# A change to a kernel

A Trainium2 kernel in raw Bass. Each change is traced through the code before it is run; then its result is given, and at the end why.

## The inputs

From the reference program:

~~~python
D_MODEL = 1024
BATCH = 1
SEQ = 1024
DEPTH = 4
DEC_BATCH = 8
DEC_SEQ = 1
PAST_LEN = 1024
PAGE_SIZE = 128
N_MIXERS = 3
N_LAYERS_A = (DEPTH + 2) // 3
N_LAYERS_B = (DEPTH + 1) // 3
N_LAYERS_C = DEPTH // 3
NORM_EPS = 1e-6
LN_EPS = 1e-5
A_EXPAND = 2
D_A = A_EXPAND * D_MODEL
CHUNK = 128
A_GROUPS = 4
HEAD_DIM = 64
N_HEADS = D_MODEL // HEAD_DIM
N_KV_HEADS = N_HEADS // 8
Q_PER_KV = N_HEADS // N_KV_HEADS
WINDOW = 128
ROPE_THETA = 10000.0
D_RNN = D_MODEL
C_BLOCKS = 4
C_BLOCK_W = D_RNN // C_BLOCKS
CONV_W = 4
LRU_C = 8.0
kernel_name = 'hybrid_gmlp_swa_rglru_decode_step'
~~~

The reference program's inputs, by name, type and shape:

~~~text
x_prompt: float32 [1, 1024, 1024]
x_sample: float32 [8, 1, 1024]
cache_b_k: float32 [1, 8, 128, 2, 64]
cache_b_v: float32 [1, 8, 128, 2, 64]
state_c_conv: float32 [1, 8, 3, 1024]
state_c_h: float32 [1, 8, 1024]
norm_pre: float32 [4, 1024]
norm_post: float32 [4, 1024]
a_w_in: float32 [2, 1024, 6144]
a_ln_g: float32 [2, 2048]
a_ln_b: float32 [2, 2048]
a_w_s: float32 [2, 4, 128, 128]
a_b_s: float32 [2, 4, 128]
a_w_out: float32 [2, 2048, 1024]
b_w_in: float32 [1, 1024, 2304]
b_sinks: float32 [1, 16]
b_w_out: float32 [1, 1024, 1024]
c_w_in: float32 [1, 1024, 2048]
c_conv_w: float32 [1, 4, 1024]
c_conv_b: float32 [1, 1024]
c_w_a: float32 [1, 4, 256, 256]
c_b_a: float32 [1, 1024]
c_w_x: float32 [1, 4, 256, 256]
c_b_x: float32 [1, 1024]
c_lam: float32 [1, 1024]
c_w_out: float32 [1, 1024, 1024]
~~~

## The kernel

This version passes the check below. Parts that the changes do not touch are left out, as marked.

~~~python
from contextlib import ExitStack
import numpy as np
import concourse.bass as bass
from concourse import mybir
F32 = mybir.dt.float32
F32R = mybir.dt.float32r
ALU = mybir.AluOpType
ACT = mybir.ActivationFunctionType
AX = mybir.AxisListType
P = 128
D = 1024
KT = D // P
T = 1024
NS = 8
NT = T + NS
CH = 3
CW = NT // CH
TILE = NT * 4
DA = 2048
MA = DA // P
NH, HD, NKV = 16, 64, 2
WIN = 128
NBLK = T // WIN
CONV = 4
NEG = -1e30
# ... lines 26 to 33 stand in the diff
    def __init__(self):
        self.unit = 0
        self.result = 0
    def take(self, units, results):
        at = self.unit, self.result
        self.unit += units
        self.result += results
        return at
class Signal:
    def __init__(self, sem, base):
        self.sem, self.base = sem, base
    def at(self, n):
        return self.sem, n + self.base
PER_LAYER = {
# ... lines 48 to 55 stand in the diff
    "g_act": (MA, 0, KT), "vout": (16, 0, 0),
}
def build(nc, io):
    with ExitStack() as ctx:
        def sem(name):
# ... lines 61 to 64 left out
        R_AT = [X_AT + KT * TILE, X_AT + KT * TILE + MA * TILE]
        S_AT = R_AT[1] + MA * TILE
        END = nc.sbuf_usable_end
        def at(name, offset, shape, dtype=F32):
            size = 4
            for n in shape[1:]:
                size *= n
            assert offset + size <= END, (name, offset + size - END)
            return nc.alloc_sbuf_tensor_at(name, shape, dtype, offset=offset)
# ... lines 74 to 85 left out
        rx = keep("rx", [P, NT])
        sq_at = small[0]
        sqt = keep("sqt", [P, NT])
        ssq = keep("ssq", [P, NT])
        vt = at("vt", sq_at, [P, NBLK, P])
        ident = keep("ident", [P, P])
        ones = keep("ones", [P, P])
# ... lines 93 to 97 left out
        cvec = keep("cvec", [P, 8, KT])
        eps = keep("eps", [P, 2])
        a_at = small[0]
        v_new = keep("v_new", [P, MA, NS])
        bs_at = small[0]
# ... lines 103 to 108 stand in the diff
        result = sem("result")
        evac = [sem("evac0"), sem("evac1")]
        consts = sem("consts")
        setup = sem("setup")
        x_in = [[sem(f"x_in{c}_{g}") for g in range(n)] for c, n in enumerate(X_PARTS)]
        x_saved = sem("x_saved")
        x_own = [sem(f"x_own{c}") for c in range(CH)]
# ... lines 116 to 120 left out
        layers = []
        shared = {}
        for i, kind in enumerate("abca"):
            L = Layer()
            L.i, L.kind, L.j = i, kind, i // 3
            hreg = [0, 1, 0, 1][i]
            H_AT, O_AT = R_AT[hreg], R_AT[1 - hreg]
            n = f"l{i}_"
            def s(name, i=i, kind=kind):
                if name not in shared:
# ... lines 131 to 136 stand in the diff
            L.sq_used, L.ssq_mm, L.root = s("sq_used"), s("ssq_mm"), s("root")
            L.x_saved, L.x_back = Signal(x_saved, 16 * CH * (i - 1)), s("x_back")
            L.saved = io["xt"] if i == 0 else io["x_save"]
            L.in_done, L.act_done = s("in_done"), s("act_done")
            L.y_hi_done, L.y_lo_done = s("y_hi_done"), s("y_lo_done")
            L.acc_done, L.ysq_done, L.yssq_done = s("acc_done"), s("ysq_done"), s("yssq_done")
            L.yssq_mm, L.yroot, L.x_new = s("yssq_mm"), s("yroot"), s("x_new")
            if kind == "a":
                L.u0, L.r0 = c.take(3 * MA + 2 * KT, 3 * MA + 2 * KT)
                L.v = at(n + "v", O_AT, [P, MA, NT])
                L.first = [L.v[:, j, :] for j in range(2)]
                L.y = L.v
                L.y_lo = at(n + "y_lo", O_AT, [P, MA, NT], F32R)
                L.y_hi = at(n + "y_hi", H_AT, [P, KT, NT], F32R)
                L.acc = at(n + "acc", H_AT + KT * TILE, [P, KT, NT])
                L.tmp = at(n + "tmp", X_AT, [P, 2, NT])
                L.ug = at(n + "ug", X_AT + 2 * TILE, [P, NT])
                L.vstage = at(n + "vstage", X_AT + 3 * TILE, [P, NT])
                L.mu = at(n + "mu", X_AT + 4 * TILE, [P, NT])
                L.rstd = at(n + "rstd", X_AT + 5 * TILE, [P, NT])
                L.vsum = at(n + "vsum", X_AT + 6 * TILE, [P, NT])
                L.wsr = at(n + "wsr", X_AT + 2 * TILE, [P, 4, P])
# ... lines 159 to 212 left out
            if kind == "c":
# ... lines 214 to 242 left out
                L.rt = at(n + "rt", o, [P, 2, NT]); o += 2 * TILE
                L.it = at(n + "it", o, [P, 2, NT]); o += 2 * TILE
                L.rc = [at(n + "rc0", o, [P, NT]), at(n + "rc1", a_at + TILE, [P, NT])]
                o += TILE
                L.hs = at(n + "hs", o, [P, NT]); o += TILE
                assert o <= X_AT + KT * TILE
# ... lines 249 to 251 left out
            L.u1 = c.unit
            layers.append(L)
        assert c.unit == N_UNITS
        final = sem("final")
        def psum_result(slot):
            return ps[:, 3 * slot:3 * slot + 3, 0:CW]
        def chunks(ap):
            return ap.rearrange("p (c n) -> p c n", c=CH)
        def tile_of(t, m):
            return t[:, m, :]
        def col_of(t, j, m):
# ... lines 263 to 279 stand in the diff
        def piece_unit(p):
            return 6 + p // 3
        def piece_tile(p):
            n, t = divmod(piece_unit(p) - 6, 4)
# ... lines 284 to 288 left out
        def _(sp):
            def weights(u):
                if u >= W_RING:
                    sp.wait_ge(result, results_at_end[u - W_RING])
# ... lines 293 to 295 left out
            def x_load(c, g):
                ks = slice(g * KT // X_PARTS[c], (g + 1) * KT // X_PARTS[c])
                sp.dma_start(x[:, ks, part(c)], io["xt"].rearrange("k p n -> p k n")[:, ks, part(c)]).then_inc(x_in[c][g], 16)
# ... lines 299 to 329 left out
            for L, prev in zip(layers, [None] + layers):
                while u < L.u1:
                    weights(u)
                    if u == L.u0 + 2 and prev is not None:
                        for c in range(CH):
                            sp.wait_ge(*prev.x_new.at(KT * c + KT))
                            sp.dma_start(io["x_save"].rearrange("k p n -> p k n")[:, :, part(c)], x[:, :, part(c)]
                                         ).then_inc(x_saved, 16)
                    if u == L.u0 + 3:
                        if prev is not None:
                            sp.wait_ge(*L.x_saved.at(16 * CH))
                        sp.wait_ge(*L.h_done.at(CH * KT))
                        sp.wait_ge(*L.sq_done.at(CH * KT))
                        layer_loads(L)
                    if L.kind == "c" and u == L.u1 - KT + 2:
                        sp.wait_ge(*L.y_lo_done.at(KT))
# ... lines 346 to 354 left out
                    if L.kind == "b" and u == L.u0 + 5:
                        sp.wait_ge(*L.k_rot.at(1))
                        sp.dma_start(io["kp"], L.kf[:, T - WIN:T]).then_inc(L.kout.sem, 16)
                        sp.dma_start(io["ks"][:, WIN - 1, :], L.kf[:, T:NT]).then_inc(L.kout.sem, 16)
                        sp.dma_start(io["ks"][:, 0:WIN - 1, :], io["kct"][:, 1:WIN, :]).then_inc(L.kout.sem, 16)
# ... lines 360 to 364 left out
                    if L.kind == "b" and u == L.u1 - KT + 2:
                        sp.wait_ge(*L.Hh.at(STEPS))
                        sp.wait_ge(*L.y_lo_done.at(1))
# ... lines 368 to 374 left out
            for c in range(CH):
                for g in range(2):
                    ks = slice(g * KT // 2, (g + 1) * KT // 2)
                    sp.wait_ge(*layers[-1].x_new.at(KT * c + (g + 1) * KT // 2))
                    sp.dma_start(io["y"].rearrange("k p n -> p k n")[:, ks, part(c)], x[:, ks, part(c)]).then_inc(final, 16)
            sp.wait_ge(final, 16 * 2 * CH)
# ... lines 381 to 396 left out
        def _(pe):
            def product(slot, w, hi, lo, ready=None, free=None, between=None):
                for k in range(KT):
                    if ready is not None:
                        pe.wait_ge(*ready(k))
                    for t, (wt, mv) in enumerate(((w_hi, hi), (w_hi, lo), (w_lo, hi))):
                        for ch in range(CH):
                            mm = nc.tensor.matmul(ps[:, 3 * slot + ch, 0:CW], wt[:, w, k, :],
                                                  mv[:, k, ch * CW:(ch + 1) * CW],
                                                  start=(k == 0 and t == 0), stop=(k == KT - 1 and t == 2))
                    if free is not None:
                        mm.then_inc(free, 1)
# ... lines 409 to 411 left out
            def unit(w, slot, u, r, hi, lo, ready=None, free=None, between=None):
                pe.wait_ge(w_lo_done, u + 1)
                if r >= 2:
                    pe.wait_ge(evac[slot], 3 * (r // 2))
                mm = product(slot, w, hi, lo, ready, free, between)
                if free is not None:
                    nc.tensor.drain().then_inc(result, 3)
                else:
                    mm.then_inc(result, 3)
            def piece_of(slot, u, ch, hi, lo):
                for k in range(KT):
                    for t, (wt, mv) in enumerate(((w_hi, hi), (w_hi, lo), (w_lo, hi))):
                        mm = nc.tensor.matmul(ps[:, 3 * slot + ch, 0:CW], wt[:, u % W_RING, k, :], mv[:, k, part(ch)],
                                              start=(k == 0 and t == 0), stop=(k == KT - 1 and t == 2))
                return mm
            def unit_by_parts(u, r, hi, lo):
                pe.wait_ge(w_lo_done, u + 1)
                for ch in range(CH):
                    pe.wait_ge(evac[r % 2], 3 * (r // 2) - 2 + ch)
                    piece_of(r % 2, u, ch, hi, lo).then_inc(result, 1)
            def units(n, u, r, hi, lo, ready=None):
                for j in range(n):
                    unit((u + j) % W_RING, (r + j) % 2, u + j, r + j, hi, lo, ready if j < 2 else None)
            def later_units(first, n, u, r, hi, lo):
                for j in range(2 * first, n):
                    unit((u + j) % W_RING, (r + j) % 2, u + j, r + j, hi, lo)
# ... lines 438 to 462 stand in the diff
                    for t, (wt, mv) in enumerate(((w_hi, L.h_hi), (w_lo, L.h_hi), (w_hi, L.h_lo))):
                        if t == 2:
                            pe.wait_ge(*L.h_done.at(KT * c + k + 1))
                        mm = nc.tensor.matmul(ps[:, 3 * j + c, 0:CW], wt[:, (u + j) % W_RING, k, :], mv[:, k, part(c)],
                                              start=(k == 0 and t == 0), stop=(k == KT - 1 and t == 2))
                    return mm
                def square_sum(k, c):
                    pe.wait_ge(*L.sq_done.at(KT * c + k + 1))
                    if k == 0:
                        if c == 1 and prev is not None:
# ... lines 473 to 485 stand in the diff
                            mm = products(0, k, 0)
# ... lines 487 to 498 stand in the diff
                            for j in range(2):
                                mm = products(j, k, c)
                                if k == KT - 1:
                                    mm.then_inc(result, 1)
# ... lines 503 to 505 left out
            def layer_a(L):
# ... lines 507 to 510 left out
                pe.wait_ge(*L.root.at(CH))
                u, r = u + MA, r + MA
                def turn(m):
                    pe.wait_ge(*L.vst.at(m + 1))
                    pe.wait_ge(*L.y_done.at(m)) if not (m == 0) else pe.wait_ge(*L.stat.at(2 * CH))
                    for b in range(NBLK):
                        mm = nc.tensor.transpose(ps[:, 6 + b // 4, (b % 4) * P:(b % 4 + 1) * P],
                                                 L.vstage[:, b * P:(b + 1) * P], ident[:, :])
                    mm.then_inc(L.vT.sem, 1)
                def mixing(m, g):
                    pe.wait_ge(*L.vt_done.at(m + 1))
                    for b in range(NBLK):
                        mm = nc.tensor.matmul(ps[:, 6 + b // 4, (b % 4) * P:(b % 4 + 1) * P], vt[:, b, :], L.ws[:, g, :],
                                              start=True, stop=True)
                    mm.then_inc(L.mix.sem, 1)
                def layer_sums(c):
# ... lines 527 to 530 left out
                    nc.tensor.matmul(ps[:, 6, 0:CW], ones[:, :], L.vsum[:, part(c)], start=True, stop=True).then_inc(L.stat_mm.sem, 1)
                    nc.tensor.matmul(ps[:, 7, 0:CW], ones[:, :], ssq[:, part(c)], start=True, stop=True).then_inc(L.stat_mm.sem, 1)
# ... lines 533 to 537 left out
                def body(m, g):
                    unit((2 * m + u) % W_RING, 0, 2 * m + u, r + 2 * m, L.h_hi, L.h_lo)
                    turn(m - 1)
                    unit((2 * m + u + 1) % W_RING, 1, 2 * m + u + 1, r + 1 + 2 * m, L.h_hi, L.h_lo,
                         free=L.h_free.sem if m == MA - 1 else None)
# ... lines 543 to 549 left out
                first = L.y_hi, Tiles([(L.y_lo, k) for k in range(KT)])
                unit(u % W_RING, 0, u, r, *first, lambda k: L.y_low.at(k + 1))
                unit((u + 1) % W_RING, 1, u + 1, r + 1, *first)
                turn(MA - 1)
                unit((u + 2) % W_RING, 0, u + 2, r + 2, *first)
                mixing(MA - 1, 3)
                unit((u + 3) % W_RING, 1, u + 3, r + 3, *first)
                later_units(2, KT, u, r, *first)
                u, r = u + KT, r + KT
# ... lines 559 to 565 stand in the diff
                def __getitem__(self, key):
                    a, k, c_ = key
                    t, m = self.places[k]
                    return t[a, m, c_]
            def layer_b(L):
                u, r = L.u0, L.r0
                pe.wait_ge(*L.vf_done.at(1))
                pe.wait_ge(*L.root.at(CH))
                for b in range(NBLK):
                    mm = nc.tensor.transpose(ps[:, 6 + b // 4, (b % 4) * P:(b % 4 + 1) * P],
                                             L.vf[:, b * P:(b + 1) * P], ident[:, :])
                mm.then_inc(L.v_tr.sem, 1)
# ... lines 578 to 581 left out
                def piece(p):
                    w, ch = u + piece_unit(p), p % 3
                    if ch == 0:
                        pe.wait_ge(w_lo_done, w + 1)
                    if p >= 2:
                        pe.wait_ge(*L.piece_read.at(p - 1))
                    else:
                        pe.wait_ge(evac[0], 3 * ((r + 6) // 2))
                    for k in range(KT):
                        for t, (wt, mv) in enumerate(((w_hi, L.h_hi), (w_hi, L.h_lo), (w_lo, L.h_hi))):
                            mm = nc.tensor.matmul(ps[:, p % 2, 0:CW], wt[:, w % W_RING, k, :], mv[:, k, part(ch)],
                                                  start=(k == 0 and t == 0), stop=(k == KT - 1 and t == 2))
                    mm.then_inc(result, 1)
                def scores(i):
# ... lines 596 to 598 left out
                    if i == 0:
                        pe.wait_ge(*L.kset.at(1))
                        pe.wait_ge(evac[0], 3 * ((r + 6) // 2))
                        pe.wait_ge(evac[1], 3 * ((r + 6) // 2))
                    else:
                        pe.wait_ge(*L.B.at(i))
                    for t in range(2):
                        for half in range(2):
                            rows = slice(HD * half, HD * half + HD)
                            mm = nc.tensor.matmul(ps[:, 2 + half, t * 2 * WIN:(t + 1) * 2 * WIN],
                                                  L.q[rows, 2 * qd + t, n * WIN:(n + 1) * WIN],
                                                  L.kd[rows, qd // 2, n * WIN:(n + 2) * WIN], start=True, stop=True)
                    mm.then_inc(L.S.sem, 1)
                def turns(i):
# ... lines 613 to 615 left out
                    for h in range(4):
                        for sb_ in range(2):
                            mm = nc.tensor.transpose(ps[:, 4 + sb_, h * P:(h + 1) * P],
                                                     L.sc[:, i % 2, h, sb_ * WIN:(sb_ + 1) * WIN], ident[:, :])
                    mm.then_inc(L.TP.sem, 1)
                def values(i):
# ... lines 622 to 628 left out
                    for sb_ in range(2):
                        for half in range(2):
                            mm = nc.tensor.matmul(ps[HD * half:HD * half + HD, 6, (i % 2) * 2 * WIN:(i % 2 + 1) * 2 * WIN],
# ... lines 632 to 634 left out
                    mm.then_inc(L.PV.sem, 1)
                def out_part(j, ch, ks):
                    w, slot = u + 18 + j, j % 2
                    for k in ks:
                        for t, (wt, mv) in enumerate(((w_hi, L.y_hi), (w_hi, L.y_lo), (w_lo, L.y_hi))):
                            mm = nc.tensor.matmul(ps[:, 3 * slot + ch, 0:CW], wt[:, w % W_RING, k, :], mv[:, k, ch * CW:(ch + 1) * CW],
                                                  start=(k == 0 and t == 0), stop=(k == KT - 1 and t == 2))
                    return mm
                def sample_scores():
                    pe.wait_ge(*L.zs.at(1))
                    for b in range(NS):
                        j, g = divmod(b, 4)
                        mm = nc.tensor.matmul(ps[32 * g:32 * g + 32, 7, j * (WIN + 1):(j + 1) * (WIN + 1)],
                                              L.qz[:, b, :], L.kc[:, b, :], start=True, stop=True)
                    mm.then_inc(L.ssS.sem, 1)
# ... lines 650 to 655 left out
                def sample_values():
# ... lines 657 to 660 left out
                    for b in range(NS):
                        j, g = divmod(b, 4)
                        mm = nc.tensor.matmul(ps[:, 7, o + b * NH:o + (b + 1) * NH], L.vc[:, b, :],
                                              L.pts[:, j, 32 * g:32 * g + NH], start=False, stop=(b == NS - 1))
                    mm.then_inc(L.ssO.sem, 1)
# ... lines 666 to 702 left out
                out_part(1, 0, range(KT))
                pe.wait_ge(*L.PC.at(STEPS))
                out_part(1, 1, range(KT))
                pe.wait_ge(*L.Lo.at(STEPS))
                pe.wait_ge(*L.y_lo_done.at(1))
# ... lines 708 to 714 stand in the diff
                def g_unit(m):
                    r_ = L.g_result(m)
                    u_ = u + KT + 3 * (m // 2) + 1 + m % 2
                    unit(u_ % W_RING, r_ % 2, u_, r_, L.h_hi, L.h_lo)
                def gate_unit(n):
# ... lines 720 to 723 left out
                    for q in range(4):
                        slot = (first + q) % 2
                        pe.wait_ge(evac[slot], 3 * ((first + q) // 2))
                        for i in range(2):
                            for t, (wt, mv) in enumerate(((w_hi, L.xc_hi[:, i]), (w_hi, L.xc_lo[i]), (w_lo, L.xc_hi[:, i]))):
                                for ch in range(CH):
                                    mm = nc.tensor.matmul(ps[:, 3 * slot + ch, 0:CW], wt[:, u_ % W_RING, 2 * q + i, :],
                                                          mv[:, ch * CW:(ch + 1) * CW],
                                                          start=(i == 0 and t == 0), stop=(i == 1 and t == 2))
                        mm.then_inc(result, 3)
                for n in range(4):
                    gate_unit(n)
# ... lines 736 to 742 stand in the diff
                if L.kind == "a":
                    layer_a(L)
                elif L.kind == "b":
                    layer_b(L)
                else:
                    layer_c(L)
            post(layers[-1], 2)
        @block.scalar
        def _(act):
# ... lines 752 to 756 left out
            act.dma_start(cvec[:], io["cvec"]).then_inc(consts, 16)
            def w_high(u):
                if u < N_UNITS:
                    act.wait_ge(w_loaded[u % W_RING], 16 * (u // W_RING + 1))
# ... lines 761 to 779 stand in the diff
                    nc.scalar.activation(rx[:, part(c)], sums, ACT.Ln, scale=1.0 / D, bias=eps[:, 0:1])
                    nc.scalar.drain()
                    nc.scalar.activation(rx[:, part(c)], rx[:, part(c)], ACT.Exp, scale=-0.5).then_inc(signal.sem, 1)
                def root_post(c):
                    act.wait_ge(*prev.yssq_mm.at(c + 1))
                    inverse_root(c, ps[:, 6, 0:CW], prev.yroot)
                def root_pre(c):
                    act.wait_ge(*L.ssq_mm.at(c + 1))
                    inverse_root(c, ps[:, 7 - c % 2, 0:CW], L.root)
                def tiles(c, ks):
                    for k in ks:
                        if prev is None:
                            act.wait_ge(x_in[c][k * X_PARTS[c] // KT], 16)
                        else:
                            act.wait_ge(*prev.x_new.at(KT * c + k + 1))
                        nc.scalar.activation(L.h_hi[:, k, part(c)], x[:, k, part(c)], ACT.Copy, scale=g_pre[:, L.i, k:k + 1]
                                             ).then_inc(L.hi_done.sem, 1)
# ... lines 797 to 803 stand in the diff
                    act.wait_ge(setup, 1)
                    w_high(0)
                    tiles(0, range(0, 2))
# ... lines 807 to 840 stand in the diff
                    tiles(2, range(6, KT))
                    root_pre(2)
                    w_high(L.u0 + 3)
            def x_back(L, tiles=range(KT)):
                for k in tiles:
                    act.dma_start(x[:, k, :], L.saved[k]).then_inc(L.x_back.sem, 16)
            def out_single(L, r):
                for m in range(LAST):
                    w_high(L.u1 - KT + m + 2)
                    act.wait_ge(result, 3 * (r + m + 1))
                    nc.scalar.activation(chunks(L.acc[:, m, :]), psum_result((r + m) % 2), ACT.Copy)
                    nc.scalar.drain().then_inc(evac[(r + m) % 2], 3)
                    act.wait_ge(*L.yssq_done.at(m)) if m else None
                    nc.scalar.activation(sqt[:], L.acc[:, m, :], ACT.Square).then_inc(L.ysq_done.sem, 1)
            def layer_a(L):
                def gelu_v(m, j):
# ... lines 857 to 861 left out
                    nc.scalar.activation(sqt[:], tile_of(L.v, m), ACT.Square).then_inc(L.vsq.sem, 1)
# ... lines 863 to 881 left out
                def read_sums(c):
                    act.wait_ge(*L.stat_mm.at(2 * c + 1))
                    nc.scalar.activation(L.mu[:, part(c)], ps[:, 6, 0:CW], ACT.Copy, scale=1.0 / DA).then_inc(L.stat.sem, 1)
                    act.wait_ge(*L.stat_mm.at(2 * c + 2))
                    nc.scalar.activation(L.rstd[:, part(c)], ps[:, 7, 0:CW], ACT.Copy, scale=1.0 / DA).then_inc(L.stat.sem, 1)
# ... lines 887 to 890 left out
                for c in range(CH):
# ... lines 892 to 894 left out
                    nc.scalar.activation(L.rstd[:, part(c)], L.rstd[:, part(c)], ACT.Exp, scale=-0.5).then_inc(L.rstd_done.sem, 1)
# ... lines 896 to 900 left out
                def high_part(m):
                    if m < KT:
                        act.wait_ge(*L.h_free.at(m + 1))
                    act.wait_ge(*L.y_done.at(m + 1))
                    early = KT <= m < KT + A_EARLY
                    nc.scalar.activation(L.y_hi_x[:, m - KT, :] if early else L.y_hi[:, m % KT, :], L.y[:, m, :], ACT.Copy
                                         ).then_inc(L.y_high.sem, 1)
# ... lines 908 to 917 left out
                def evacuate(m):
                    act.wait_ge(result, 3 * (r + m + 1))
                    nc.scalar.activation(chunks(L.acc[:, m, :]), psum_result(m % 2), ACT.Copy)
                    nc.scalar.drain().then_inc(evac[m % 2], 3)
# ... lines 922 to 930 left out
                act.wait_ge(result, 3 * (L.r0 + 3 * MA + KT))
# ... lines 932 to 936 left out
                for m in range(LAST):
                    w_high(L.u1 - KT + m + 2)
                    act.wait_ge(*L.acc_done.at(m + 1))
                    act.wait_ge(*L.yssq_done.at(m)) if m else None
                    nc.scalar.activation(sqt[:], L.acc[:, m, :], ACT.Square).then_inc(L.ysq_done.sem, 1)
                act.wait_ge(*L.vout.at(16))
            def layer_b(L):
                def swap(src):
                    for a in range(4):
                        b = a ^ 1
                        rows, other = slice(32 * a, 32 * a + 32), slice(32 * b, 32 * b + 32)
                        act.dma_start(L.sw[rows, :], src(other)).then_inc(L.sw_done.sem, 16)
# ... lines 949 to 985 left out
                def copies(i):
# ... lines 987 to 989 left out
                    nc.scalar.activation(L.pt[:, i % 2], ps[:, 4:6, :], ACT.Copy).then_inc(L.PC.sem, 1)
# ... lines 991 to 1013 left out
                nc.scalar.activation(L.y_hi[:, :, T:NT], L.ys[:], ACT.Copy).then_inc(L.ssH.sem, 1)
                highs(STEPS - 1)
                out_single(L, L.r0 + 2 * KT + 2)
            def layer_c(L):
# ... lines 1018 to 1021 left out
                def y_high(m):
                    act.wait_ge(*L.y_done.at(m + 1))
                    nc.scalar.activation(L.y_hi[:, m, :], L.it[:, m % 2, :], ACT.Copy).then_inc(L.y_hi_done.sem, 1)
# ... lines 1025 to 1029 left out
                def conv_high(n):
                    act.wait_ge(*L.conv_done.at(2 * n + 2))
                    for t in range(2):
                        nc.scalar.activation(L.xc_hi[:, t, :], L.xc[:, 2 * n + t, :], ACT.Copy).then_inc(L.xh.sem, 1)
                def gate(m, q, dst, vec):
                    res = L.gate_result(m, q)
                    act.wait_ge(result, 3 * (res + 1))
                    nc.scalar.activation(chunks(dst[:, m % 2, :]), psum_result(res % 2), ACT.Sigmoid, bias=cvec[:, vec, m:m + 1])
                    nc.scalar.drain().then_inc(evac[res % 2], 3)
# ... lines 1039 to 1047 left out
                def i_gate(m):
                    if m >= 2:
                        act.wait_ge(*L.y_lo_done.at(m - 1))
# ... lines 1051 to 1085 left out
                y_high(KT - 1)
                w_high(L.u0 + KT + 13)
                out_single(L, L.r0 + KT + 24)
            for L, prev in zip(layers, [None] + layers):
                cross(prev, L)
                (layer_a if L.kind == "a" else layer_b if L.kind == "b" else layer_c)(L)
            cross(layers[-1], None)
        @block.vector
        def _(dve):
            V = nc.vector
            V.memset(zero[:], 0.0)
            V.memset(ones[:], 1.0)
# ... lines 1098 to 1100 left out
            dve.wait_ge(gains, 16)
            def w_low(u):
                if u < N_UNITS:
                    dve.wait_ge(w_hi_done, u + 1)
                    V.tensor_tensor(w_lo[:, u % W_RING], w_raw[:, u % W_RING], w_hi[:, u % W_RING], ALU.subtract
# ... lines 1106 to 1119 stand in the diff
                        V.scalar_tensor_tensor(L.h_lo[:, k, part(c)], x[:, k, part(c)], g_pre[:, L.i, k:k + 1], L.h_hi[:, k, part(c)],
                                               ALU.mult, ALU.subtract).then_inc(L.h_done.sem, 1)
                def tiles(c, ks):
                    for k in ks:
                        if prev is not None:
                            if k == 0:
                                dve.wait_ge(*prev.yroot.at(c + 1))
                                dve.wait_ge(*prev.x_back.at(16 * (KT - A_EARLY if prev.kind == "a" else KT)))
                                if prev.kind == "a":
                                    dve.wait_ge(x_own[c], 16 * (prev.j + 1))
                            if k % 2 == 0:
                                acc = prev.acc[:, k:k + 2, part(c)]
                                V.tensor_tensor(acc, acc, rx[:, part(c)].rearrange("p (o n) -> p o n", o=1).to_broadcast([P, 2, CW]),
                                                ALU.mult)
                                V.drain()
                            V.scalar_tensor_tensor(x[:, k, part(c)], prev.acc[:, k, part(c)], g_post[:, prev.i, k:k + 1],
                                                   x[:, k, part(c)], ALU.mult, ALU.add).then_inc(prev.x_new.sem, 1)
                            if L is not None and k == 0:
                                V.drain()
                            if k:
                                low(c, k - 1)
                            if k == KT - 1:
                                V.drain()
                                low(c, k)
                        else:
                            low(c, k)
                def first_reads(c):
                    dve.wait_ge(*L.root.at(c + 1))
                    dve.wait_ge(result, pair_done(L.r0, 1, c))
                    for j in range(2):
                        V.tensor_tensor(L.first[j][:, part(c)], ps[:, 3 * j + c, 0:CW], rx[:, part(c)], ALU.mult).then_inc(evac[j], 1)
                if prev is None:
                    w_low(0)
                    tiles(0, range(0, 2))
# ... lines 1154 to 1183 stand in the diff
                tiles(2, range(KT))
                if L is not None:
                    first_reads(1)
                    first_reads(2)
                    w_low(L.u0 + 3)
                    V.drain()
            def add_up(total, part, first):
                if first:
                    V.tensor_copy(total[:], part)
                else:
                    V.tensor_tensor(total[:], total[:], part, ALU.add)
            def read(out, slot, r):
                dve.wait_ge(result, 3 * r)
                V.tensor_tensor(chunks(out), psum_result(slot), chunks(rx[:]), ALU.mult)
                V.drain().then_inc(evac[slot], 3)
            def yssq(L):
                for m in range(LAST):
                    w_low(L.u1 - KT + m + 2)
                    dve.wait_ge(*L.ysq_done.at(m + 1))
                    add_up(ssq, sqt[:], m == 0)
                    V.drain().then_inc(L.yssq_done.sem, 1)
            def layer_a(L):
# ... lines 1206 to 1263 left out
                for c in range(CH):
# ... lines 1265 to 1269 left out
                    V.tensor_scalar(L.rstd[:, part(c)], L.rstd[:, part(c)], 0.0, None, ALU.max).then_inc(L.var_done.sem, 1)
                read_g(0)
                w_low(L.u0 + MA + 3)
                dve.wait_ge(*L.rstd_done.at(CH))
                def low_part(m):
                    dve.wait_ge(*L.y_high.at(m + 1))
                    early = KT <= m < KT + A_EARLY
                    V.tensor_tensor(L.y_lo[:, m, :], L.y[:, m, :], L.y_hi_x[:, m - KT, :] if early else L.y_hi[:, m % KT, :],
                                    ALU.subtract).then_inc(L.y_low.sem, 1)
# ... lines 1279 to 1308 left out
                for m in range(LAST):
                    w_low(L.u1 - KT + m + 2)
                    dve.wait_ge(result, 3 * (r + m + 1))
                    V.tensor_tensor(chunks(L.acc[:, m, :]), psum_result(m % 2), chunks(L.acc[:, m, :]), ALU.add)
                    V.drain().then_inc(evac[m % 2], 3)
                    V.drain().then_inc(L.acc_done.sem, 1)
                    dve.wait_ge(*L.ysq_done.at(m + 1))
                    add_up(ssq, sqt[:], m == 0)
                    V.drain().then_inc(L.yssq_done.sem, 1)
            def layer_b(L):
# ... lines 1319 to 1360 left out
                def read_piece(p):
                    j, ch = piece_unit(p), p % 3
                    is_q, m = piece_tile(p)
                    dve.wait_ge(result, 3 * (r + 6) + p + 1)
# ... lines 1365 to 1368 left out
                    if ch == 2:
                        V.drain().then_inc(L.in_done.sem, 1)
                        V.drain().then_inc(evac[j % 2], 3)
# ... lines 1372 to 1398 left out
                def lows(i):
                    qd, n = divmod(i, NBLK)
                    dve.wait_ge(*L.Hh.at(i + 1))
                    V.tensor_tensor(L.y_lo[:, 2 * qd:2 * qd + 2, cols(n)], L.gate[:, 2 * qd:2 * qd + 2, cols(n)],
                                    L.y_hi[:, 2 * qd:2 * qd + 2, cols(n)], ALU.subtract).then_inc(L.Lo.sem, 1)
# ... lines 1404 to 1449 left out
                def sample_outputs():
                    dve.wait_ge(*L.ssO.at(1))
                    o = 2 * P + NH
                    for kv in range(2):
                        src = ps[HD * kv:HD * kv + HD, 7, o:o + P].rearrange("p (b k t r) -> p k r t b", b=NS, k=2, t=4)
# ... lines 1455 to 1496 left out
                V.tensor_tensor(L.y_lo[:, :, T:NT], L.ys[:], L.y_hi[:, :, T:NT], ALU.subtract).then_inc(L.y_lo_done.sem, 1)
                lows(STEPS - 1)
                yssq(L)
            def layer_c(L):
# ... lines 1501 to 1574 left out
                def low(m):
                    dve.wait_ge(*L.y_hi_done.at(m + 1))
                    V.tensor_tensor(L.y_lo[:, m, :], L.it[:, m % 2, :], L.y_hi[:, m, :], ALU.subtract)
                    V.drain().then_inc(L.y_lo_done.sem, 1)
# ... lines 1579 to 1658 left out
    for j, kind in ((0, "a"), (0, "b"), (0, "c"), (1, "a")):
# ... lines 1660 to 1726 left out
~~~

## The check

Each version is built for the chip and then run in the instruction-level simulator with its race detector on. The run must end, and the outputs must be finite and agree with the reference within bounds. A version can fail by a data race, a semaphore race, a deadlock, NaN or inf, wrong values, a read of memory that it has not written, or a refusal by the build. The simulator fills memory that was never written with NaN and refuses most reads of bytes that still belong to an earlier tile.

## Change 1, to the kernel above

~~~diff
--- before.py
+++ after.py
@@ -26,8 +26,8 @@
 W_RING = 3
 SCALE = HD ** -0.5
 A_EARLY = 3
-LAST = KT - 2
-SQ_RING = 6
+LAST = KT - 3
+SQ_RING = 15
 X_PARTS = (4, 2, 2)
 N_UNITS = (3 * MA + 2 * KT) * 2 + (2 * KT + 2 + KT) + (2 * KT + 4 + KT)
 class Counts:
@@ -48,8 +48,8 @@
     "hi_done": (CH * KT,) * 3, "h_done": (CH * KT,) * 3, "sq_done": (CH * KT,) * 3, "sq_used": (CH * (KT - 1),) * 3,
     "ssq_mm": (CH,) * 3, "root": (CH,) * 3,
     "x_back": (16 * (KT - A_EARLY), 16 * KT, 16 * KT), "in_done": (3 * MA, 2 * KT + 2, KT), "act_done": (MA, KT, 0),
-    "y_hi_done": (0, 0, KT), "y_lo_done": (0, 1, KT), "h_free": (KT, 0, 0), "y_high": (MA, 0, 0), "y_low": (MA, 0, 0), "acc_done": (LAST + 2 * CH, 0, 0), "ysq_done": (LAST + 2 * CH,) * 3,
-    "yssq_done": (LAST + CH,) * 3, "yssq_mm": (CH,) * 3, "yroot": (CH,) * 3, "x_new": (CH * KT,) * 3,
+    "y_hi_done": (0, 0, KT), "y_lo_done": (0, 1, KT), "h_free": (KT, 0, 0), "y_high": (MA, 0, 0), "y_low": (MA, 0, 0), "acc_done": (LAST + 3 * CH, 0, 0), "ysq_done": (LAST + 3 * CH,) * 3,
+    "yssq_done": (LAST + 2 * CH,) * 3, "yssq_mm": (CH,) * 3, "yroot": (CH,) * 3, "x_new": (CH * KT,) * 3,
     "ws_in": (64, 0, 0), "ws_done": (1, 0, 0), "vsq": (MA, 0, 0),
     "vsum_done": (2 * MA, 0, 0), "stat_mm": (2 * CH, 0, 0), "stat": (2 * CH, 0, 0), "var_done": (CH, 0, 0), "rstd_done": (CH, 0, 0), "vst": (MA, 0, 0), "vT": (MA, 0, 0),
     "vt_done": (MA, 0, 0), "mix": (MA, 0, 0), "y_done": (MA, 0, KT), "u_act": (MA, 0, 0),
@@ -103,6 +103,7 @@
         bs_bc = keep("bs_bc", [P, 4, P])
         corner = keep("corner", [P, 4])
         sq_ring = at("sq_ring", a_at + 4608, [P, CH, CW])
+        sq_own = at("sq_own", a_at + 2592, [P, CW])
         ps = ctx.enter_context(nc.psum_tensor("ps", [P, 8, 512], F32))
         w_loaded = [sem(f"w_loaded{j}") for j in range(W_RING)]
         w_hi_done, w_lo_done = sem("w_hi_done"), sem("w_lo_done")
@@ -131,6 +132,7 @@
                     shared[name] = sem(name)
                 before = sum(PER_LAYER[name]["abc".index(k)] for k in "abca"[:i]) if name in PER_LAYER else 0
                 return Signal(shared[name], before)
+            L.squares = at(n + "squares", O_AT + (0 if i and layers[-1].kind == "a" else KT * TILE), [P, 3, NT])
             L.h_hi = at(n + "h_hi", H_AT, [P, KT, NT], F32R)
             L.h_lo = at(n + "h_lo", H_AT + KT * TILE, [P, KT, NT], F32R)
             L.hi_done, L.h_done, L.sq_done = s("hi_done"), s("h_done"), s("sq_done")
@@ -263,17 +265,23 @@
             return t[:, j, m:m + 1]
         def part(c):
             return slice(c * CW, (c + 1) * CW)
-        def square_place(c, k):
+        def square_place(L, c, k):
             s_ = (KT * c + k) % SQ_RING
-            return sq_ring[:, s_, :] if s_ < CH else sqt[:, part(s_ - CH)]
+            if s_ < 9:
+                return L.squares[:, s_ // CH, part(s_ % CH)]
+            return sq_ring[:, s_ - 9, :] if s_ < 12 else sqt[:, part(s_ - 12)]
         results_at_end = []
         for L in layers:
             L.r1 = L.r0 + (L.u1 - L.u0 if L.kind != "c" else 2 * KT + 16 + KT)
             for u in range(L.u0, L.u1):
                 n = L.result_of(u) if L.kind == "c" else L.r0 + u - L.u0
-                results_at_end.append(3 * n + 3 if u not in (L.u0, L.u1 - 2) else 3 * n + 5)
+                results_at_end.append(3 * n + (7 if u == L.u1 - 3 else 5 if u in (L.u0, L.u1 - 2) else 3))
         def pair_done(r, j, c):
             return 3 * r + 2 * c + j + 1
+        def triple_done(L, j, c):
+            return 3 * (L.r1 - 3) + 3 * c + j + 1
+        def triple_slot(j):
+            return (j + 1) % 2
         STEPS = 4 * NBLK
         def piece_range(i):
             return range(min(36, 1 + 3 * i // 2), min(36, 1 + 3 * (i + 1) // 2))
@@ -438,25 +446,29 @@
             def post(L, c):
                 if c:
                     pe.wait_ge(*L.yroot.at(c))
-                pe.wait_ge(*L.yssq_done.at(LAST + c + 1))
-                pe.wait_ge(*L.ysq_done.at(LAST + 2 * c + 2))
+                pe.wait_ge(*L.yssq_done.at(LAST + 2 * c + 2))
+                pe.wait_ge(*L.ysq_done.at(LAST + 3 * c + 3))
                 nc.tensor.matmul(ps[:, 6, 0:CW], ones[:, :], ssq[:, part(c)], start=True, stop=False)
                 nc.tensor.matmul(ps[:, 6, 0:CW], ones[:, :], rx[:, part(c)], start=False, stop=True).then_inc(L.yssq_mm.sem, 1)
-            def last_pair(L, hi, lo):
-                u, r = L.u1 - 2, L.r1 - 2
+            def last_triple(L, hi, lo):
+                u, r = L.u1 - 3, L.r1 - 3
                 def piece(j, c):
+                    slot = triple_slot(j)
                     if c == 0:
                         pe.wait_ge(w_lo_done, u + j + 1)
-                    pe.wait_ge(evac[j], 3 * (r // 2) - 2 + c)
-                    piece_of(j, u + j, c, hi, lo).then_inc(result, 1)
+                    pe.wait_ge(evac[slot], 3 * (r // 2) + 2 * c + 1 if j == 2 else 3 * ((r + j) // 2))
+                    piece_of(slot, u + j, c, hi, lo).then_inc(result, 1)
                 piece(0, 0)
                 piece(1, 0)
+                piece(2, 0)
                 piece(0, 1)
                 post(L, 0)
                 piece(1, 1)
+                piece(2, 1)
                 piece(0, 2)
                 post(L, 1)
                 piece(1, 2)
+                piece(2, 2)
             def first_pair(L, prev):
                 u, r = L.u0, L.r0
                 def products(j, k, c):
@@ -473,13 +485,13 @@
                             pe.wait_ge(*prev.yroot.at(CH))
                         if c == 2:
                             pe.wait_ge(*L.root.at(1))
-                    mm = nc.tensor.matmul(ps[:, 7 - c % 2, 0:CW], ones[:, :], square_place(c, k), start=(k == 0), stop=(k == KT - 1))
+                    mm = nc.tensor.matmul(ps[:, 7 - c % 2, 0:CW], ones[:, :], square_place(L, c, k), start=(k == 0), stop=(k == KT - 1))
                     mm.then_inc(*((L.ssq_mm.sem, 1) if k == KT - 1 else (L.sq_used.sem, 1)))
                 pe.wait_ge(w_lo_done, u + 1)
                 for c in range(CH):
                     for j in range(2):
                         if r:
-                            pe.wait_ge(evac[j], 3 * (r // 2) - 2 + c)
+                            pe.wait_ge(evac[j], 3 * (r // 2) + (2 * c - 4 if j == triple_slot(2) else c - 2))
                     if c == 0:
                         for k in range(KT):
                             pe.wait_ge(*L.hi_done.at(k + 1))
@@ -487,12 +499,12 @@
                             if k == KT - 1:
                                 mm.then_inc(result, 1)
                             square_sum(k, 0)
+                            if k == 3 and prev is not None:
+                                post(prev, 2)
                         pe.wait_ge(w_lo_done, u + 2)
                         for k in range(KT):
                             mm = products(1, k, 0)
                         mm.then_inc(result, 1)
-                        if prev is not None:
-                            post(prev, 2)
                     else:
                         for k in range(KT):
                             pe.wait_ge(*L.hi_done.at(KT * c + k + 1))
@@ -559,7 +571,7 @@
                 second = (Tiles([(L.y_hi_x, k) if k < A_EARLY else (L.y_hi, k) for k in range(KT)]),
                           Tiles([(L.y_lo, KT + k) for k in range(KT)]))
                 units(LAST, u, r, *second, lambda k: L.y_low.at(KT + k + 1))
-                last_pair(L, *second)
+                last_triple(L, *second)
             class Tiles:
                 def __init__(self, places):
                     self.places = places
@@ -708,7 +720,7 @@
                 for j in range(2):
                     out_part(j, 2, range(KT)).then_inc(result, 3)
                 later_units(1, LAST, u + 18, r + 18, L.y_hi, L.y_lo)
-                last_pair(L, L.y_hi, L.y_lo)
+                last_triple(L, L.y_hi, L.y_lo)
             def layer_c(L):
                 u, r = L.u0, L.r0
                 later_units(2, KT, u, r, L.h_hi, L.h_lo)
@@ -736,7 +748,7 @@
                     g_unit(2 * n)
                     g_unit(2 * n + 1)
                 units(LAST, u + KT + 12, r + KT + 24, L.y_hi, L.y_lo, lambda k: L.y_lo_done.at(k + 1))
-                last_pair(L, L.y_hi, L.y_lo)
+                last_triple(L, L.y_hi, L.y_lo)
             pe.wait_ge(setup, 1)
             for L, prev in zip(layers, [None] + layers):
                 first_pair(L, prev)
@@ -761,19 +773,19 @@
                     nc.scalar.activation(w_hi[:, u % W_RING], w_raw[:, u % W_RING], ACT.Copy).then_inc(w_hi_done, 1)
             def cross(prev, L):
                 def out_squares(j, c):
-                    n = LAST + 2 * c + j
+                    n, slot = LAST + 3 * c + j, triple_slot(j)
                     if prev.kind == "a":
                         act.wait_ge(*prev.acc_done.at(n + 1))
                         src = prev.acc[:, LAST + j, part(c)]
                     else:
-                        act.wait_ge(result, pair_done(prev.r1 - 2, j, c))
-                        src = ps[:, 3 * j + c, 0:CW]
-                    if j == 0 and c == 0:
-                        act.wait_ge(*prev.yssq_done.at(LAST))
-                    nc.scalar.activation((rx if j else sqt)[:, part(c)], src, ACT.Square).then_inc(prev.ysq_done.sem, 1)
+                        act.wait_ge(result, triple_done(prev, j, c))
+                        src = ps[:, 3 * slot + c, 0:CW]
+                    if j < 2:
+                        act.wait_ge(*prev.yssq_done.at(LAST + 2 * c + j))
+                    nc.scalar.activation(rx[:, part(c)] if j == 2 else sq_own[:, :], src, ACT.Square).then_inc(prev.ysq_done.sem, 1)
                     if prev.kind != "a":
-                        nc.scalar.activation(prev.acc[:, LAST + j, part(c)], src, ACT.Copy).then_inc(evac[j], 1)
-                    elif j == 1:
+                        nc.scalar.activation(prev.acc[:, LAST + j, part(c)], src, ACT.Copy).then_inc(evac[slot], 1)
+                    elif j == 2:
                         act.dma_start(x[:, 2:2 + A_EARLY, part(c)], prev.saved.rearrange("k p n -> p k n")[:, 2:2 + A_EARLY, part(c)]
                                       ).then_inc(x_own[c], 16)
                 def inverse_root(c, sums, signal):
@@ -797,7 +809,7 @@
                         n = KT * c + k - SQ_RING
                         if n >= 0:
                             act.wait_ge(*(L.ssq_mm.at(n // KT + 1) if n % KT == KT - 1 else L.sq_used.at(n - n // KT + 1)))
-                        nc.scalar.activation(square_place(c, k), x[:, k, part(c)], ACT.Square).then_inc(L.sq_done.sem, 1)
+                        nc.scalar.activation(square_place(L, c, k), x[:, k, part(c)], ACT.Square).then_inc(L.sq_done.sem, 1)
                 nc.scalar.preload_act_table_set("natural_log_exp_and_others")
                 if prev is None:
                     act.wait_ge(gains, 16)
@@ -807,34 +819,36 @@
                     w_high(1)
                     tiles(0, range(2, KT))
                 else:
-                    out_squares(0, 0)
-                    if L is not None:
-                        w_high(L.u0)
-                    out_squares(1, 0)
+                    def h_tiles(c, ks):
+                        if L is not None:
+                            tiles(c, ks)
+                    def next_weight(j):
+                        if L is not None:
+                            w_high(L.u0 + j)
+                    w_high(prev.u1 - 1)
+                    for j in range(3):
+                        out_squares(j, 0)
                     out_squares(0, 1)
                     root_post(0)
-                    if L is not None:
-                        tiles(0, range(0, 2))
+                    h_tiles(0, range(0, 2))
                     out_squares(1, 1)
-                    if L is not None:
-                        tiles(0, range(2, 5))
+                    h_tiles(0, range(2, 4))
+                    out_squares(2, 1)
+                    h_tiles(0, range(4, 7))
                     out_squares(0, 2)
-                    if L is not None:
-                        tiles(0, range(5, 6))
                     root_post(1)
-                    if L is not None:
-                        tiles(0, range(6, KT))
-                    if L is not None:
-                        w_high(L.u0 + 1)
-                        tiles(1, range(0, 2))
+                    h_tiles(0, range(7, KT))
+                    h_tiles(1, range(0, 1))
+                    next_weight(0)
                     out_squares(1, 2)
-                if L is not None:
-                    tiles(1, range(0 if prev is None else 2, 6))
-                if prev is not None:
+                    h_tiles(1, range(1, 3))
+                    out_squares(2, 2)
+                    next_weight(1)
+                    h_tiles(1, range(3, 7))
                     root_post(2)
                 if L is not None:
+                    tiles(1, range(0 if prev is None else 7, KT))
                     root_pre(0)
-                    tiles(1, range(6, KT))
                     w_high(L.u0 + 2)
                     tiles(2, range(0, 6))
                     root_pre(1)
@@ -1106,14 +1120,17 @@
                                     ).then_inc(w_lo_done, 1)
             def cross(prev, L):
                 def out_add(j, c):
-                    dve.wait_ge(result, pair_done(prev.r1 - 2, j, c))
-                    acc = prev.acc[:, LAST + j, part(c)]
-                    V.tensor_tensor(acc, ps[:, 3 * j + c, 0:CW], acc, ALU.add)
-                    V.drain().then_inc(evac[j], 1)
-                    V.drain().then_inc(prev.acc_done.sem, 1)
-                def out_sum(c):
-                    dve.wait_ge(*prev.ysq_done.at(LAST + 2 * c + 1))
-                    V.tensor_tensor(ssq[:, part(c)], ssq[:, part(c)], sqt[:, part(c)], ALU.add).then_inc(prev.yssq_done.sem, 1)
+                    if prev.kind == "a":
+                        slot = triple_slot(j)
+                        dve.wait_ge(result, triple_done(prev, j, c))
+                        acc = prev.acc[:, LAST + j, part(c)]
+                        V.tensor_tensor(acc, ps[:, 3 * slot + c, 0:CW], acc, ALU.add)
+                        V.drain().then_inc(evac[slot], 1)
+                        V.drain().then_inc(prev.acc_done.sem, 1)
+                def out_sum(j, c):
+                    dve.wait_ge(*prev.ysq_done.at(LAST + 3 * c + j + 1))
+                    V.tensor_tensor(ssq[:, part(c)], ssq[:, part(c)], sq_own[:, :], ALU.add).then_inc(prev.yssq_done.sem, 1)
+                    V.drain()
                 def low(c, k):
                     if L is not None:
                         dve.wait_ge(*L.hi_done.at(KT * c + k + 1))
@@ -1154,30 +1171,34 @@
                     w_low(1)
                     tiles(0, range(2, KT))
                 else:
-                    adds = prev.kind == "a"
-                    if adds:
-                        out_add(0, 0)
-                    out_sum(0)
-                    if L is not None:
-                        w_low(L.u0)
-                    if adds:
-                        out_add(1, 0)
-                        out_add(0, 1)
-                    out_sum(1)
+                    def next_weight(j):
+                        if L is not None:
+                            w_low(L.u0 + j)
+                    out_add(0, 0)
+                    w_low(prev.u1 - 1)
+                    out_sum(0, 0)
+                    out_add(1, 0)
+                    out_sum(1, 0)
+                    out_add(2, 0)
+                    out_add(0, 1)
+                    out_sum(0, 1)
                     tiles(0, range(0, 2))
-                    if adds:
-                        out_add(1, 1)
-                    tiles(0, range(2, 5))
-                    if adds:
-                        out_add(0, 2)
-                    out_sum(2)
-                    tiles(0, range(5, KT))
-                    if L is not None:
-                        w_low(L.u0 + 1)
+                    out_add(1, 1)
+                    out_sum(1, 1)
+                    tiles(0, range(2, 4))
+                    out_add(2, 1)
+                    tiles(0, range(4, 6))
+                    out_add(0, 2)
+                    tiles(0, range(6, KT))
+                    out_sum(0, 2)
                     tiles(1, range(0, 2))
-                    if adds:
-                        out_add(1, 2)
-                tiles(1, range(0 if prev is None else 2, KT))
+                    next_weight(0)
+                    out_add(1, 2)
+                    out_sum(1, 2)
+                    tiles(1, range(2, 4))
+                    out_add(2, 2)
+                    next_weight(1)
+                tiles(1, range(0 if prev is None else 4, KT))
                 if L is not None:
                     first_reads(0)
                     w_low(L.u0 + 2)
~~~

### Trace

1. Hunks in order.
- Constants: `LAST` 6 to 5, `SQ_RING` 6 to 15. `PER_LAYER`: `acc_done` and `ysq_done` become 5+9=14, `yssq_done` 5+6=11.
- New `sq_own` [P,336] at `a_at+2592`; new `L.squares` [P,3,NT] at `O_AT` or `O_AT+KT*TILE`.
- `square_place`, `results_at_end`, `triple_done`, `triple_slot` are changed or new.
- PE: `post`, `last_triple`, evac waits in `first_pair`, `post(prev, 2)` moved to k == 3 of the first c=0 loop.
- ACT and DVE: `cross` reordered, `sq_own` used for outputs j=0,1 and `rx` for j=2.

2. Space. CW is 1032/3=344, so one part is 1376 bytes and TILE is 4128. `sq_own` covers a_at+2592 to a_at+3968; `sq_ring` covers a_at+4608 to a_at+8736. These are disjoint from each other. `sq_at`, `a_at` and `bs_at` are `small[0]` at three different points, since `keep` advances it; `vt` at `sq_at` is 4096 bytes, in the bytes of `sqt`, and does not overlap `sq_own`. `vt` is used in layer a's mixing, which ends before the output units finish. Other names placed at `sq_at` and `a_at` are in left-out lines. `rc1` at `a_at+TILE` starts at 4128, past 3968.

3. Does `sq_own` overwrite anything that PE still reads? `out_squares(0,0)` waits for results of the last triple, and PE completes matmuls in program order, so mixing and values are finished. The `vt` of the next layer is written after `cross`. That closes it for the visible tenants.

4. `L.squares` for layer i: 12384 bytes. For i=1 (previous kind a) it is at O_AT=R_AT[0] (hreg 1), which is the previous a's H_AT: `y_hi` occupies the first KT tiles and `acc` the next KT. For i=0 and for i=2,3 it is at O_AT+KT*TILE. For i=1, writes into the first 3 tiles of the previous `y_hi` begin in `tiles(0, range(0,2))`, after `root_post(0)`, while the PE may still be running `piece(…,2)`, which reads `second` = `Tiles([(L.y_hi_x, k) if k < A_EARLY else (L.y_hi, k)])`. A_EARLY is 3, so tiles k=0,1,2 are read from `y_hi_x`, and on PE `y_hi` tiles 0..2 are read only by the first group. So the three tiles of squares fit the three free tiles exactly. The first group finishes before the last triple's results. Closed by `(L.y_hi_x, k) if k < A_EARLY`.

5. For i=2, previous kind b: O_AT = R_AT[1], b's H_AT; +KT*TILE is b's `h_lo` region. Layer i=3, previous c: O_AT=R_AT[0], c's H_AT, +KT*TILE. The b and c placements of y_hi, y_lo and acc are in left-out lines (159 to 251), so whether tiles 8 to 10 of that region are idle while the last triple runs is not shown. For i=0 no earlier tenant exists; the region is `O_AT+KT*TILE` and layer a's `v` [P,MA,NT] lies at O_AT across it: `v` tiles 8 to 10 are written after the pre-norm, and `first_reads` writes only tiles 0 and 1.

6. For i=1, does layer b write its O_AT tiles 0..2 early? `L.first` of b is in left-out lines. `first_reads(0)` on DVE follows `L.root.at(1)`, that is ssq of part 0 complete, while squares of parts 1 and 2 are still in use. For i=3 (kind a), `first` is `v` tiles 0,1 at O_AT, and squares are at tiles 8..10, disjoint. For b, `first` cannot be located.

7. Square ring. n = KT*c+k runs 0..23; slot s_=n%15. For s_<9, `squares[:, s_//3, part(s_%3)]`; 9..11 `sq_ring`; 12..14 `sqt` part 0..2. Reuse waits on n-15: for n=15 (c=1,k=7) it is n=0, `sq_used.at(1)`; for n=22, n-15=7, 7%8==7, `ssq_mm.at(1)`; for n=23, 8, `sq_used.at(8-1+1=8)`. `sq_used` counts 7 per part: after part 0 it is 7, and square 8 is the 8th. Correct.

8. Does `sqt` conflict? Slot 12 is n=12 (c=1,k=4). `out_squares` no longer uses `sqt` (it uses `sq_own` and `rx`), so the only earlier user is `out_single`, whose last read by DVE `add_up` increments `yssq_done` LAST=5. `out_squares(0,0)` waits `yssq_done.at(LAST+0)` =5. So `sqt` is free. Closed by `act.wait_ge(*prev.yssq_done.at(LAST + 2 * c + j))`.

9. Result order. PE `last_triple` issues (0,0),(1,0),(2,0),(0,1),(1,1),(2,1),(0,2),(1,2),(2,2), one result each: 3*(r1-3)+3c+j+1. `triple_done` agrees. `results_at_end`: unit u1-3 ends at piece (0,2), seventh of its base: 3n+7. u1-2, n=r1-2, ends at (1,2), 8th from 3(r1-3), i.e. 3(n-1)+8=3n+5. u1-1 ends at 9th: 3n+3. All right.

10. Parity. r1 must be even, for `triple_slot(0)=1` to match r1-3 odd. a: 3*16+16=64 from 0; b: 26; c: 2*8+16+8=40, all even. Slots 1,0,1. For LAST=5 units, base even: slots 0,1,0,1,0, then 1,0,1. Good. `out_single` uses `(r+m)%2` with r even.

11. Evac counts, r=r1-3 odd. Let r1=64: r=61. piece(0,c) waits evac[1] >= 3*((61)//2)=90; slot 1 results before 61 are 1,3,..,59: 30 units, 90. Piece(1): evac[0] >= 3*(62//2)=93; slot 0 results 0..60: 31, 93. Piece (2,c): evac[1] >= 3*30+2c+1 = 91, 93, 95. Slot 1 evacuation order in DVE: (0,0),(2,0),(0,1),(2,1),(0,2),(2,2), so (0,0) is count 91, (0,1) is 93, (0,2) is 95. Right for c=0,1,2 respectively. The drains each carry one increment for a; for b and c the ACT copy increments in the same order (0,0),(1,0),(2,0),(0,1)…. Good.

12. Piece (2,0) writes bank 3 after (0,0) evacuated, but ACT squares read it too for b/c: ACT is one queue and the copy follows the square in order. Piece (0,1) needs only evac[1] 90. `first_pair` waits with r=64: j=0: slot 0, evac[0] >= 96+c-2 = 94, 95, 96; evac[0] pre-triple 93, (1,0) 94. Good. j=1: 96+2c-4= 92, 94, 96: after (2,0) 92, (2,1) 94, (2,2) 96. Good.

13. Deadlock question: does `post` block a needed piece? `post(0)` is after (0,1) and waits `yssq_done` LAST+2 and `ysq_done` LAST+3. ACT: squares j=0,1,2 c=0. `out_squares(1,0)` waits `yssq_done` LAST+1, from DVE `out_sum(0,0)`, which follows `out_add(0,0)` and `w_low(prev.u1-1)`. That w_low waits `w_hi_done` u1, from ACT `w_high(prev.u1-1)` first in cross, before `out_squares(0,0)`. Its `w_loaded` needs unit u1-4's buffer (W_RING 3) finished: unit u1-4 is the LAST-th single unit, result 3n+3. SP's wait is met before the triple. PE piece (2,0) needs w_lo u1, available after `out_add(0,0)`, which needs only (0,0). No cycle.

14. Which weights did singles issue? `out_single` and `yssq` call `w_high/w_low(u1-KT+m+2)` for m in 0..4: u1-6..u1-2. So u1-1 is left for cross. Complete. For w_hi ring safety, `w_high(u1-1)` overwrites the slot of u1-4: `w_loaded` implies PE finished it. It also waits for DVE's w_low of u1-4, earlier, implied by that result.

15. Next weights. `next_weight(0)`: u=L.u0 overwrites unit u1-3, result 3n+7 = piece (0,2). ACT: after `h_tiles(1, range(0,1))`, before `out_squares(1,2)`. Piece (0,2) precedes `post(1)` and comes after `post(0)`, which is satisfied. Fine. `next_weight(1)`: slot of u1-2, result piece (1,2), and ACT issues it after `out_squares(2,2)`. PE (1,2) follows `post(1)`, which waits `yroot.at(1)`, `yssq_done` LAST+4, `ysq_done` LAST+6. `w_high(L.u0+2)` follows `root_pre(0)`, overwriting u1-1.

16. `post(1)` on PE: `ysq_done` LAST+6 from `out_squares(2,1)`, in ACT after `h_tiles(0, range(2,4))`. Those need x_new 1..4 from DVE `tiles(0, 0..2)`, `out_add(1,1)`, `out_sum(1,1)`, `tiles(0, 2..4)`. DVE `out_sum(1,1)` needs `ysq_done` LAST+5 from ACT `out_squares(1,1)`, after h_tiles(0,0..2), whose x_new 1,2 come before. DVE's `low(0,0)` in tiles k=1 needs hi_done 1, from ACT on x_new 1: fine. `low(0,1)` is at k=2.
`out_squares(1,1)` needs `yssq_done` LAST+3 from `out_sum(0,1)`, before tiles. Good. For a, `acc_done.at(n+1)` with n=LAST+3+1 =>9+1: DVE adds in order (0,0),(1,0),(2,0),(0,1),(1,1): `out_add(1,1)` is fifth: LAST+5=10. Good.

17. `rx` hazard: `out_squares(2,c)` writes `rx[:, part(c)]`; `root_post(c)` later overwrites it by the inverse root, after `yssq_mm.at(c+1)`, which follows `post(c)` reading rx. DVE tiles(c) read rx part c after `yroot`. Then `root_pre(c)` rewrites rx part c: `root_pre(0)` is after tiles(1, 7), whose x_new KT+8 is later than DVE's tiles(0) reads. Does earlier layer work read rx? For a and c/b, `read` uses rx on previous units; for slot evacuation those are done before the last results. Closed. `sq_own`: single buffer, write (1,0) waits for `out_sum(0,0)`; write (0,1) waits LAST+2. Closed; `out_sum`'s increments are per instruction on completion.

18. ssq chain in DVE: `out_sum(0,c)` writes part c then `V.drain()`, then `out_sum(1,c)`. Fine. Each `add_up` is followed by a drain. PE `post` reads ssq part c after LAST+2c+2. Good.

19. `post(prev,2)` moved inside k loop at k==3, c=0, using bank 6 while `square_sum` c=0 accumulates in bank 7 (7-c%2): different banks. It waits `yroot.at(2)`, `yssq_done` LAST+6, `ysq_done` LAST+9. PE at k=0..3 requires hi_done 1..4 and sq_done 1..4, w_lo of u0+0 (`w_lo_done, u+1`). ACT: `out_squares(2,2)` is reached after `next_weight(0)`, h_tiles(1, 1..3). Squares n up to 10 (c=1,k=2): below 15, so no `sq_used` wait. That explains the ring of 15. Up to `root_post(2)`: h_tiles(1, 3..7) reach n=14, still no wait. So ACT never waits on PE's square sums before `root_post(2)`.

20. DVE on this stretch: `out_sum(0,2)` after `tiles(0, 6..KT)`; needs ysq LAST+7, ACT `out_squares(0,2)` after h_tiles(0,4..7), which need x_new 7. DVE `tiles(0, 6..8)`: k=6 emits x_new 7 and low(0,5); k=7 emits x_new 8, low(0,6), low(0,7), which waits hi_done 8. ACT hi 8 comes in `h_tiles(0, range(7,KT))`, after `out_squares(0,2)` and `root_post(1)`. `root_post(1)` waits `yssq_mm` 2 from `post(1)`, already satisfiable. `out_squares(0,2)` waits `acc_done` for (0,2), `out_add(0,2)`, before DVE tiles 6, and `yssq_done` LAST+4, done. No cycle. ACT `h_tiles(1, 0..1)` needs x_new 9 from DVE tiles(1,0), after `out_sum(0,2)`. Then `w_high(u0)`, `out_squares(1,2)`. DVE `tiles(1,0..2)`: k=1 low(1,0) needs hi_done 9: fine. `w_low(u0)` needs ACT w_high(u0). `out_add(1,2)`, `out_sum(1,2)`: ACT (1,2) needs yssq LAST+5 from `out_sum(0,2)`. ACT h_tiles(1,1..3) needs x_new 10 and 11; DVE tiles(1,2..4) after out_sum(1,2), fine. `low(1,2)` at k=3 needs hi 11: ACT does it, needing x_new 11 at k=2. Fine. ACT `out_squares(2,2)` needs `out_add(2,2)`, after tiles(1, 2..4). DVE `w_low(u0+1)` waits ACT `next_weight(1)`, after `out_squares(2,2)`. Good. x_new 16 for h_tiles(1,7): DVE tiles(1,4..8).

21. Part 1 start in DVE `tiles(1,0)` waits `yroot.at(2)` (root_post(1)) and `x_own[1]` for a, issued by ACT's DMA in `out_squares(2,1)`. Part 0 needs `x_own[0]` after `out_squares(2,0)`. Part 2 similarly. The DMA reloads x tiles 2..4, which a's `ug`, `vstage` and `wsr` or `y_hi_x` used: `y_hi_x` must sit there, A_EARLY tiles, at part(c). The DMA for part c must follow PE's read of `y_hi_x` part c by all three units: out_squares(2,c) waits acc_done of (2,c), i.e. PE piece (2,c) complete, the last of part c. Closed by `elif j == 2`.

22. PSUM bank pairs: `post` writes bank 6 while ACT reads it in root_post(c). `post(1)` waits `yroot.at(1)`, which is after the Ln read. `post(2)` waits yroot 2. First-layer square_sum for c==1 uses bank 6 and waits `prev.yroot.at(CH)` under `if c == 1 and prev is not None`. Bank 7 c=2 waits `root.at(1)`. Good.

23. End `cross(layers[-1], None)`: ACT calls `w_high(prev.u1-1)`; its h_tiles and next_weight vanish; `root_post(2)` is under the else, reached. DVE `tiles` with L None: `low` returns; x_new proceeds. `post(layers[-1], 2)` stands on PE. DVE tail `tiles(1,4..)`, `tiles(2)`. ACT `out_squares(2,1)` depends only on DVE adds. PE `post(0)` sits before (1,1): fine.

24. `x_back` count and `acc` tiles: acc tiles LAST..7 = 5,6,7 are preloaded for a by `evacuate` calls in left-out lines. `act.wait_ge(result, 3*(L.r0+3*MA+KT))` stands before the left-out lines 932 to 936. In the first group of a all KT units copy to acc by `evacuate`, which appears independent of LAST. Hardcoded left-out uses of the pair are not visible.

25. `L.squares` for b to c and c to a remains unsettled: the old code needed no such place. For i=2, tiles 8..10 of b's region are b's `h_lo` tiles 0..2; b's projections are over, and the visible sample/out lines use y_hi, y_lo, acc of unknown address. The layout chooses a special offset only after kind a, which matches a's acc at H_AT+KT*TILE. For i=1, layer b's `first` at O_AT would collide with squares if it lay in tiles 0..2 and `first_reads(0)` ran early. ACT orders squares parts 1 and 2, with n=15..23 reusing slots 0..8 of squares; `first_reads(0)` in DVE does not wait for PE's read of square n=15, so an overlap in slot 0 would be a race. No printed line fixes b's `first`.

26. Forecast: slots, result numbers, evac thresholds and cross-engine waits all agree, and no printed line fails. The riskiest new access is `L.squares` inside a region of the previous layer; after kind a it is closed by `(L.y_hi_x, k) if k < A_EARLY`, while b and c rest on unseen placements. A pass is the likelier result, with a data race over `L.squares` as the main alternative.

Verdict before the run: it passes the check (chance of passing: 71 in 100).

### Result

The version passed the check. It also gave the right result on a Trainium2 chip.

## Why change 1 passed

A near version deadlocked:

~~~text
DeadlockException: Deadlock detected!
simulate(): machine quiescent with 20 timeline(s) still parked — deadlock:
  core 0 I-16800: parked on SemWait { wait: SyncWait { sync_type: semaphore, id: 139, ant_name: Some("x_new"), wait_mode: sem_ge_imm, wait_value: Some(7), wait_reg: None }, receive_overhead_ns: 8 }
  core 0 I-19305: parked on SemWait { wait: SyncWait { sync_type: semaphore, id: 135, ant_name: Some("ysq_done"), wait_mode: sem_ge_imm, wait_value: Some(12), wait_reg: None }, receive_overhead_ns: 7 }
[cut]
~~~

From that version to this one:

~~~diff
--- before.py
+++ after.py
@@ -1190,8 +1190,8 @@
                     tiles(0, range(4, 6))
                     out_add(0, 2)
+                    tiles(0, range(6, KT))
                     out_sum(0, 2)
-                    tiles(0, range(6, KT))
+                    tiles(1, range(0, 2))
                     next_weight(0)
-                    tiles(1, range(0, 2))
                     out_add(1, 2)
                     out_sum(1, 2)
~~~

The easiest place to break was the DVE order in `cross` around the last output part, which must interleave with the ACT order. ACT runs `h_tiles(0, range(4, 7))` before `out_squares(0, 2)`. The former waits for `x_new` up to 7, and the latter raises `ysq_done` to LAST+7 = 12.

DVE's `out_sum(0, 2)` waits for that 12, so the DVE instruction that raises `x_new` to 7 has to stand before it. Here `tiles(0, range(6, KT))` stands above `out_sum(0, 2)`.

In the near version it stood below. ACT then waited for `x_new` 7 while DVE waited for `ysq_done` 12. The message prints both waits; that they belong to ACT and DVE is likely, as it names no engine.

The other moved line closes a second cycle. ACT's `next_weight(0)` comes after `h_tiles(1, range(0, 1))`, which needs `x_new` 9. DVE's `w_low` waits for that high part, so `tiles(1, range(0, 2))` must precede DVE's `next_weight(0)`. The near run stopped earlier, so this second cycle alone was not run.

The rule comes from the code: each engine issues its own list in order, so a wait must not precede an instruction that its producer needs.

The trace in hindsight. Step 20 decided it. It put `out_squares(0,2)` behind `x_new` 7 and DVE's `tiles(0, 6..KT)` before the wait for LAST+7, and then checked `x_new` 9 against `w_low(u0)`; these are the two orders that differ in the near version.

Step 8 is false in "the only earlier user is `out_single`": `layer_a` writes `sqt` in its own `LAST` loop and in the `vsq` square. Its conclusion stands, since the wait for `yssq_done` LAST covers that loop too.

Step 1 is false in "`sq_own` [P,336]": the shape is `[P, CW]` and CW is 344, as step 2 computes, so the byte range of `sq_own` stands. Step 22's "First-layer" is also wrong: under `prev is not None` the wait for `prev.yroot` stands in the first pair of every layer but the first.

Steps 2, 3, 5, 6, 21, 24 and 25 rested partly on left-out lines. The pass settles, for the simulator's checks, the open doubt over `L.squares` after layers b and c and over layer b's `first`.

To carry over. When work in a cross-layer pipeline is reordered on two in-order engines, write both lists side by side and check that each wait's producer does not stand behind something that the waiting engine issues later.
